# A change to a kernel

A Trainium2 kernel in Tile. Each change is traced through the code before it is run; then its result is given, and at the end why.

## The inputs

From the reference program:

~~~python
D_MODEL = 1024
BATCH = 1
SEQ = 512
DEPTH = 2
F32 = jnp.float32
NEG = -1e30
LN_EPS = 1e-5
RMS_EPS = 1e-6
DN_ALPHA = (2.0 * DEPTH) ** 0.25
DN_BETA = (8.0 * DEPTH) ** -0.25
A_HEADS = 4
A_DK = 128
A_DV = 128
A_CHUNK = 64
A_KW = A_HEADS * A_DK
A_VW = A_HEADS * A_DV
B_WIDTH = 512
B_GROUP = 16
B_GROUPS = B_WIDTH // B_GROUP
B_STATE = 64
DT_MIN = 1e-3
DT_MAX = 1e-1
HEAD_DIM = 64
C_HEADS = 8
C_KV = 2
WINDOW = 128
D_HEADS = 8
D_KV = 2
MOBA_BLOCK = 256
MOBA_TOPK = 3
MOBA_QCHUNK = 64
C_QW = C_HEADS * HEAD_DIM
C_KVW = C_KV * HEAD_DIM
D_QW = D_HEADS * HEAD_DIM
D_KVW = D_KV * HEAD_DIM
EV_IN = 2 * A_KW + 2 * A_VW + B_WIDTH
EV_MIX = A_VW + B_WIDTH
OD_IN = C_QW + 2 * C_KVW + D_QW + 2 * D_KVW
OD_MIX = C_QW + D_QW
N_GROUPS = 4
EXP_PER_GROUP = 4
N_EXPERTS = N_GROUPS * EXP_PER_GROUP
EXP_HIDDEN = 256
EXP_TOPK = 2
kernel_name = 'hybrid_hgrn2_s5_swa_moba_hmoe'
~~~

The reference program's inputs, by name, type and shape:

~~~text
x: float32 [1, 512, 1024]
hgrn_lb_logits: float32 [3, 512]
ev_w_in: float32 [1, 1024, 2560]
ev_a_norm: float32 [1, 512]
ev_s5_a_re: float32 [1, 32, 64]
ev_s5_a_im: float32 [1, 32, 64]
ev_s5_log_dt: float32 [1, 32]
ev_s5_b_re: float32 [1, 32, 64, 16]
ev_s5_b_im: float32 [1, 32, 64, 16]
ev_s5_c_re: float32 [1, 32, 16, 64]
ev_s5_c_im: float32 [1, 32, 16, 64]
ev_s5_d: float32 [1, 512]
ev_s5_w_glu: float32 [1, 512, 1024]
ev_w_out: float32 [1, 1024, 1024]
od_w_in: float32 [1, 1024, 1536]
od_sinks: float32 [1, 8]
od_w_out: float32 [1, 1024, 1024]
ln1_g: float32 [2, 1024]
ln1_b: float32 [2, 1024]
moe_w_group: float32 [2, 1024, 4]
moe_b_group: float32 [2, 4]
moe_w_expert: float32 [2, 1024, 16]
moe_b_expert: float32 [2, 16]
moe_w_gate_up: float32 [2, 16, 1024, 512]
moe_w_down: float32 [2, 16, 256, 1024]
ln2_g: float32 [2, 1024]
ln2_b: float32 [2, 1024]
~~~

## The kernel

This version passes the check below. Parts that the changes do not touch are left out, as marked.

~~~python
from contextlib import ExitStack
from itertools import islice
import concourse.bass as bass
import concourse.tile as tile
from concourse import mybir
from concourse.masks import make_identity
F32 = mybir.dt.float32
F32R = mybir.dt.float32r
BF = mybir.dt.bfloat16
I32 = mybir.dt.int32
U8 = mybir.dt.uint8
AF = mybir.ActivationFunctionType
# ... lines 13 to 23 left out
NOV = 7
NTILE = NEXP + NOV
# ... lines 26 to 31 left out
YB = 1, 2, 2, 5, 0
# ... lines 33 to 132 left out
class Trunk:
    def __init__(self, tc, ctx, ins, out, dbg=None):
        self.tc, self.nc, self.I, self.out, self.dbg = tc, tc.nc, ins, out, dbg or {}
        pool = lambda name, **k: ctx.enter_context(tc.tile_pool(name=name, **k))
        self.cst = pool("cst", bufs=1)
        self.up = pool("up", bufs=NUNIT)
# ... lines 139 to 152 left out
        return self.up.tile([128, 2048], dt, name="u")
# ... lines 154 to 251 left out
        I, st, nc = self.I, self.st, self.nc
# ... lines 253 to 352 left out
    def even(self, x):
        nc, tc, I = self.nc, self.tc, self.I
        with ExitStack() as es:
# ... lines 356 to 386 left out
            def values():
# ... lines 388 to 392 left out
                W = [self.chunk(c["v"] + i, 1 - i) for i in range(2)]
# ... lines 394 to 400 left out
                for i in range(2, 4):
                    W = self.chunk(c["v"] + i)
# ... lines 403 to 481 left out
        nc, hg, I = self.nc, self.hg, self.I
# ... lines 483 to 579 left out
        nc, s5, I = self.nc, self.s5, self.I
# ... lines 581 to 588 left out
        nc, s5, I = self.nc, self.s5, self.I
# ... lines 590 to 640 left out
        nc, s5, I = self.nc, self.s5, self.I
# ... lines 642 to 711 left out
        at = lambda i: [w[:, :, i - 1] for w in self.pw]
# ... lines 713 to 776 left out
        return t
    def s5_inputs(self, q):
        G = self.nc.gpsimd
        t1, t2, u1, u2 = self.s5_powers(self.Bb, q, 1, 3, "v")
        for g in range(2):
            sl = blk(g, 64)
            for i in range(2):
                G.tensor_copy(self.VT[i][sl, :, 3, g, :], self.Bb[i][sl, 4 * q:4 * q + 4, :])
            G.tensor_tensor(self.VT[0][sl, :, 2::-1, g, :], t1[sl], t2[sl], op=SUB)
            G.tensor_tensor(self.VT[1][sl, :, 2::-1, g, :], u1[sl], u2[sl], op=ADD)
    def s5_outputs(self, q):
        G, EP = self.nc.gpsimd, self.EPs[q % 2]
        t1, t2, u1, u2 = self.s5_powers(self.C, q, 1, 4, "e")
        G.tensor_tensor(u1, u1, u2, op=ADD)
        for g in range(2):
            sl = blk(g, 64)
            G.tensor_copy(EP[0][sl, :, 0, g, :], self.C[0][sl, 4 * q:4 * q + 4, :])
            G.tensor_scalar(EP[1][sl, :, 0, g, :], self.C[1][sl, 4 * q:4 * q + 4, :], -1.0, None, op0=MUL)
            G.tensor_tensor(EP[0][sl, :, 1:5, g, :], t1[sl], t2[sl], op=SUB)
            G.tensor_scalar(EP[1][sl, :, 1:5, g, :], u1[sl], -1.0, None, op0=MUL)
    def s5_batches(self, U, tabs):
        nc, s5, I = self.nc, self.s5, self.I
        Vv = nc.vector
        big = lambda nm: s5.tile([128, 4, 128], F32, name=nm)
        Y = U.rearrange("c r j g n -> c r j (g n)")
        f2 = lambda a: a.rearrange("p r c -> p (r c)")
        for q in range(4):
            ps, EP = slice(4 * q, 4 * q + 4), self.EPs[q % 2]
            Vm = []
            for i in range(2):
                tp = self.tp()
                for r in range(4):
                    nc.tensor.transpose(tp[:, blk(r)], self.VT[i][:, r].rearrange("p j g n -> p (j g n)"), self.idf)
                v = big(f"V{i}")
                nc.scalar.copy(v, tp.rearrange("p (r f) -> p r f", r=4))
                Vm.append(v)
            tp = self.tp()
            for r in range(4):
                nc.tensor.transpose(tp[:, blk(r)], U[:, 4 * q + r].rearrange("c j g n -> c (j g n)"), self.idf)
            ut = big("ut")
            nc.scalar.copy(ut, tp.rearrange("p (r f) -> p r f", r=4))
            nc.gpsimd.tensor_mul(Y[:, ps], Y[:, ps],
                                 self.dp[:, ps].rearrange("c r g n -> c r (g n)").unsqueeze(2).to_broadcast([128, 4, 4, 32]))
            nc.gpsimd.tensor_copy(self.R4[:, :, 1:128], self.r4[:, ps].unsqueeze(2).to_broadcast([128, 4, 127]))
            tm = self.tp()
            for r in range(4):
                for i in range(2):
                    nc.tensor.matmul(tm[0:32, blk(r)], self.BB[i][:, 4 * q + r].rearrange("p g n -> p (g n)"),
                                     EP[i][:, r, 0:4].rearrange("p k g n -> p (k g n)"),
                                     start=i == 0, stop=i == 1)
            tmv = tm.rearrange("p (r k f) -> p r k f", r=4, k=4)
            for j in range(4):
                nc.scalar.copy(self.MM[blk(j, 32), :, j:4, :], tmv[0:32, :, 0:4 - j, :])
            if q < 3:
                self.s5_inputs(q + 1)
                self.s5_outputs(q + 1)
            run_all(tabs)
            Tc, Ts = self.Tc[:, ps], self.Ts[:, ps]
            yield YB[0]
            dps = []
            for i in range(2):
                d = self.sd()
                for r in range(4):
                    nc.tensor.matmul(d[:, blk(r)], Vm[i][:, r, :], ut[:, r, :], start=True, stop=True)
                dps.append(d.rearrange("p (r c) -> p r c", r=4))
            g1, g2, h1, h2 = big("g1"), big("g2"), big("h1"), big("h2")
            Vv.tensor_mul(g1, dps[0], Tc)
            Vv.tensor_mul(h1, dps[1], Ts)
            Vv.tensor_mul(g2, dps[1], Tc)
            Vv.tensor_mul(h2, dps[0], Ts)
            Vv.tensor_add(g1, g1, h1)
            Vv.tensor_sub(g2, g2, h2)
            yield YB[1]
            Vv.tensor_tensor_scan(f2(h1), f2(self.R4), f2(g1), 0.0, op0=MUL, op1=ADD)
            Vv.tensor_tensor_scan(f2(h2), f2(self.R4), f2(g2), 0.0, op0=MUL, op1=ADD)
            a, b = slice(0, 127), slice(1, 128)
            Vv.tensor_mul(g1[:, :, a], h1[:, :, a], Tc[:, :, a])
            Vv.tensor_mul(g2[:, :, a], h2[:, :, a], Ts[:, :, a])
            yield YB[2]
            Vv.tensor_sub(self.H[0][:, :, b], g1[:, :, a], g2[:, :, a])
            Vv.tensor_mul(g1[:, :, a], h1[:, :, a], Ts[:, :, a])
            Vv.tensor_mul(g2[:, :, a], h2[:, :, a], Tc[:, :, a])
            Vv.tensor_add(self.H[1][:, :, b], g1[:, :, a], g2[:, :, a])
            yield YB[3]
            yp = self.sd()
            for r in range(4):
                o = yp[:, blk(r)]
                nc.tensor.matmul(o, ut[:, r, :], self.MM[:, r].rearrange("p l f -> p (l f)"), start=True, stop=False)
                for i in range(2):
                    nc.tensor.matmul(o, self.H[i][:, r, :], EP[i][:, r, 1:5].rearrange("p k g n -> p (k g n)"),
                                     start=False, stop=i == 1)
            Vv.tensor_add(Y[:, ps], Y[:, ps], yp.rearrange("c (r l f) -> c r l f", r=4, l=4))
            yield YB[4] if q < 3 else 3
        self.Y = Y
    def glu_prep(self, U):
        nc = self.nc
        Y = self.Y
        Yg = self.unit4(F32)
        for l in range(4):
            nc.scalar.activation(Yg[:, l].rearrange("c (g r n) -> c r g n", g=2, n=16),
                                 Y[:, :, l].rearrange("c r (g n) -> c r g n", g=2), AF.Gelu_apprx_tanh)
        yield 2
        self.gh, self.gl = self.unit4(), self.unit4()
        for fb in range(4):
            tp = self.tp()
            for l in range(4):
                nc.tensor.transpose(tp[:, blk(l)], Yg[:, l, blk(fb)], self.idf)
            v = lambda t: t[:, fb, :].rearrange("p (c l) -> p l c", l=4)
            self.hilo(tp.rearrange("p (l c) -> p l c", l=4), v(self.gh), v(self.gl))
            yield 1
    def glu(self):
        nc = self.nc
        W = [self.st.get(self.c["glu"] + k, 3 - k) for k in range(4)]
        self.zh, self.zl = self.unit4(), self.unit4()
        for fb in range(4):
            z = []
            for half in range(2):
                a = self.acc()
                s = blk(4 * half + fb)
                for k in range(4):
                    self.mm3(a, W[k][0][:, s], W[k][1][:, s], self.gh[:, k, :], self.gl[:, k, :], k == 0, k == 3)
                z.append(a)
                yield
            if fb == 1:
                self.st.split_upto(self.c["glu"] + 4)
            sg = self.hg.tile([128, 512], F32, name="sg", bufs=2)
            nc.scalar.activation(sg, z[1], AF.Sigmoid)
            zz = self.hg.tile([128, 512], F32, name="zz", bufs=2)
            nc.vector.tensor_mul(zz, z[0], sg)
            self.hilo(zz, self.zh[:, fb, :], self.zl[:, fb, :])
    def wo_start(self, layer):
        self.wacc = [self.acc() for _ in range(NT)]
    def mixk(self, layer, i):
        first = layer == 0
        h, l = (self.zh, self.zl) if (i < 4) == first else (self.yh, self.yl)
        return h[:, i % 4, :], l[:, i % 4, :]
    def wo_k(self, layer, h, chunks):
        for c in chunks:
            hi, lo = self.chunk(self.c[f"wo{layer}{h}"] + c)
            for tt in range(NT):
                for kk in range(2):
                    i = 2 * c + kk
                    mh, ml = self.mixk(layer, i)
                    self.mm3(self.wacc[tt], mh[:, blk(tt)], ml[:, blk(tt)], hi[:, kk], lo[:, kk], i == 0, i == 7)
                yield
    def wo_finish(self, layer, x):
        nc, mo, I = self.nc, self.mo, self.I
        V = nc.vector
        res, mv, sts, rs = [], [], [], []
        for tt in range(NT):
            r = mo.tile([128, D], F32, name="row", bufs=self.nrow)
            if layer == 0:
                nc.sync.dma_start(r, x[blk(tt), :])
            res.append(r)
        wg, we = [mo.tile([128, KD, n], F32, name="wr" + str(n), bufs=1) for n in (4, 16)]
        q = nc.sync
        for h in range(2):
            q.dma_start(wg[:, blk(h, 4)], I["moe_w_group"][layer][blk(h, 512)].rearrange("(p j) e -> p j e", p=128))
            q.dma_start(we[:, blk(h, 4)], I["moe_w_expert"][layer][blk(h, 512)].rearrange("(p j) e -> p j e", p=128))
        self.lnparams(I["ln1_g"][layer], I["ln1_b"][layer], q)
        bg = mo.tile([128, 2, KD], F32, name="bg", bufs=1)
        for i, nm in enumerate(("ln1_b", "ln1_g")):
            for h in range(2):
                q.dma_start(bg[:, i, blk(h, 4)], I[nm][layer][blk(h, 512)].rearrange("(p j) -> p j", p=128))
        bb = mo.tile([128, 20], F32, name="bb", bufs=1)
        q.dma_start(bb[:, 0:4], I["moe_b_group"][layer].rearrange("(o e) -> o e", o=1).to_broadcast([128, 4]))
        q.dma_start(bb[:, 4:20], I["moe_b_expert"][layer].rearrange("(o e) -> o e", o=1).to_broadcast([128, 16]))
# ... lines 944 to 957 left out
        W = [self.chunk(self.c[f"wo{layer}1"] + c, 3 - c) for c in range(4)]
# ... lines 959 to 1012 left out
        at = {}
# ... lines 1014 to 1042 left out
        nc, tc, I, c = self.nc, self.tc, self.I, self.c
        with ExitStack() as es:
            at = self.at = es.enter_context(tc.tile_pool(name="at", bufs=1))
# ... lines 1046 to 1076 left out
    def attention_side(self, put):
# ... lines 1078 to 1084 left out
        W = []
# ... lines 1086 to 1109 left out
        for h in range(2):
            W = [self.chunk(c["wo10"] + 2 * h + i, 1 - i) for i in range(2)]
# ... lines 1112 to 1188 left out
    def att_scores(self, job, d):
        nc, at = self.nc, self.at
        m, tt, g, p = job
        k0 = max(0, tt - 1) if m == 0 else 0
        W = (tt + 1 - k0) * 128
# ... lines 1194 to 1268 left out
    def router(self, layer, lg, between):
# ... lines 1270 to 1361 left out
        be, z, tl = t([8]), t([8]), t([8])
        V.reduce_sum(be, pe.rearrange("p e q -> p q e"), axis=AX.X)
        V.reciprocal(w, w)
        V.scalar_tensor_tensor(z, be, 15.0, eidq, op0=ADD, op1=SUB)
# ... lines 1366 to 1387 left out
        oe, oi = t([NOV, 16]), t([8])
        V.tensor_tensor(oe, io.unsqueeze(1).to_broadcast([128, NOV, 16]),
                        self.iof[:, 0:NOV].unsqueeze(2).to_broadcast([128, NOV, 16]), op=ALU.is_le)
        V.reduce_sum(oi[:, 0:NOV], oe, axis=AX.X)
        V.tensor_copy(self.oint[:, 7:8], io[:, 15:16])
        V.tensor_scalar(self.oint[:, 0:NOV], oi[:, 0:NOV], 15.0, None, op0=ALU.min)
# ... lines 1394 to 1457 left out
    def moe(self, layer, lg, between, start, before, after, finish):
        nc, tc, mo, I = self.nc, self.tc, self.mo, self.I
# ... lines 1460 to 1490 left out
        products(0, (2, 3), xt)
        self.gather(ORD[4])
        hh = self.hidden(ORD[0], hp)
        for e in range(NEXP):
            more = e + 1 < NEXP
            if e + 5 <= NEXP + 1:
                self.gather(ORD[e + 5] if e + 5 < NEXP else e + 5)
            if e:
                scatter()
            if more:
                xt = xn
                products(e + 1, (0,), xt)
            ht = self.hiddenT(hh)
            if e == 0:
                run_all(router)
            if more:
                products(e + 1, (1,), xt)
                if e + 2 < NEXP:
                    xn = self.xgT(ORD[e + 2])
                products(e + 1, (2, 3), xt)
                hh = self.hidden(ORD[e + 1], hp)
            if e == 0:
                start()
            if e == 1 and stay:
                nc.gpsimd.memset(ylast, 0.0)
                nc.gpsimd.memset(tok, -1.0)
            if e == 2:
                self.lnparams(I["ln2_g"][layer], I["ln2_b"][layer], nc.gpsimd)
            if e == 3:
                nov = nc.values_load(self.oint[0:1, 7:8], min_val=0, max_val=NOV)
                oex = [nc.values_load(self.oint[0:1, o:o + 1], engines=[mybir.EngineType.SP], min_val=0, max_val=NEXP - 1)
                       for o in range(NOV)]
            scatter = self.down(ORD[e], ht, lambda k: st.get(c + k))
            c += 2
        scatter()
        gu, dn = I["moe_w_gate_up"][layer], I["moe_w_down"][layer]
        def load(o, u):
            r = self.rx.tile([128, 2048], F32, name="rx") if u < 2 else self.unit(F32)
            ex = bass.ds(oex[o], 1)
            if u < 2:
                nc.sync.dma_start(r.rearrange("p (k f) -> p k f", k=4),
                                  gu[ex, blk(u, 512), :].rearrange("o (p k) f -> p (o k) f", k=4))
            else:
                nc.sync.dma_start(r.rearrange("p (k f) -> p k f", k=2), dn[ex].rearrange("o (p k) f -> p (o k) f", k=2))
            return r
        def part(r, i, pool=False):
            t = self.unit(F32R).rearrange("p (s f) -> p s f", s=2)
            self.hilo(r[:, blk(i % 2, 1024)], t[:, 0], t[:, 1], pool)
            return t
        first = [load(0, u) for u in range(3)]
        before()
        def overflow(o, r0, W, xt):
            s = NEXP + o
            if o and stay:
                self.scatter(s - 1, ylast)
            if o == 0:
                r0, r1, r2 = first
                W = [part(r0, i) for i in range(2)]
                xt = self.xgT(s)
            else:
                r1, r2 = load(o, 1), load(o, 2)
            if o + 1 < NOV:
                r0 = load(o + 1, 0)
            W += [part(r1, 2), part(r1, 3), part(r2, 4), part(r2, 5)]
            hp = self.acc()
            for i in range(4):
                self.gate_up(hp, xt, i, *[W[i][:, j].rearrange("p (k f) -> p k f", k=2) for j in range(2)])
            hh = self.hidden(s, hp)
            if o + 1 < NOV:
                xt = self.xgT(s + 1)
            if o + 2 < NOV:
                self.gather(s + 2)
            ht = self.hiddenT(hh)
            Wd = W[4:]
            if o + 1 < NOV:
                W = [part(r0, i) for i in range(2)]
            scatter = self.down(s, ht, lambda k: (Wd[k][:, 0], Wd[k][:, 1]), ylast if stay else None)
            if stay:
                nc.gpsimd.tensor_copy(tok, self.toki[:, s:s + 1])
            else:
                scatter()
            return r0, W, xt
        state = None, None, None
        for o in range(NOV):
            with tc.If(nov > o):
                state = overflow(o, *state)
        rows = []
        mv = mo.tile([128, NT, 2], F32, name="bnmv4", bufs=1)
        for tt in range(NT):
            r = mo.tile([128, D], F32, name="row", bufs=self.nrow)
            self.after(nc.sync.dma_start(r, self.yd[blk(tt), :]), *self.sc[-4:])
            rows.append(r)
        after()
        V = nc.vector
        g, b = self.lnp
        t = lambda nm: mo.tile([128, NT], F32, name=nm, bufs=1)
        rs, sm, ss = t("lnrs"), t("lnsm"), t("lnss")
        nm = t("lnnm")
        def stats(tt):
            s = mo.tile([128, 2, 6], F32, name="bnst", bufs=4)
            for h in range(2):
                self.ln_stats(s, rows[tt], h)
            V.bn_aggr(mv[:, tt, :], s)
            return mv[:, tt, 0:1], SUB
        def sums(tt):
            nc.scalar.activation(self.xg[tt - 2], rows[tt], AF.Identity, accum_out=sm[:, tt:tt + 1])
        def means():
            V.tensor_scalar(nm[:, 2:4], sm[:, 2:4], -1.0 / D, None, op0=MUL)
        def squares(tt):
            nc.scalar.activation(self.xg[tt - 2], rows[tt], AF.Square, bias=nm[:, tt:tt + 1], accum_out=ss[:, tt:tt + 1])
        def scale(a, z):
            s = slice(a, z)
            if a < 2:
                yield from self.rsqrt_steps(rs[:, s], mv[:, s, 1], z - a, mo)
            else:
                yield from self.rsqrt_steps(rs[:, s], ss[:, s], z - a, mo, of=D)
        def norm(tt):
            r = rows[tt]
            m, op = (mv[:, tt, 0:1], SUB) if tt < 2 else (nm[:, tt:tt + 1], ADD)
            V.scalar_tensor_tensor(r, r, m, g, op0=op, op1=MUL)
            V.scalar_tensor_tensor(r, r, rs[:, tt:tt + 1], b, op0=MUL, op1=ADD)
        if layer == 0:
            stats(0)
            run_all(scale(0, 1))
            norm(0)
            stats(1)
            finish(0, rows[0])
            sums(2)
            sums(3)
            run_all(scale(1, 2))
            means()
            norm(1)
            squares(2)
            squares(3)
            run_all(scale(2, 4))
            finish(1, rows[1])
            for tt in (2, 3):
                norm(tt)
                finish(tt, rows[tt])
        else:
            y = self.unit(F32R).rearrange("p (s f) -> p s f", s=2)
            oh = self.unit4()[:, :, 0:128]
            V.tensor_scalar(t4, self.b128, -1.0, tok, op0=MUL, op1=ADD)
            V.tensor_tensor(oh, self.iof.unsqueeze(1).to_broadcast([128, NT, 128]), t4.unsqueeze(2).to_broadcast([128, NT, 128]),
                            op=ALU.is_equal)
            for c in range(2):
                self.hilo(ylast[:, blk(c, 512)], y[:, 0, blk(c, 512)], y[:, 1, blk(c, 512)])
            S = [[f() for _ in range(2)] for f in (self.sd, self.tp, self.acc, self.acc)]
            sh = mo.tile([128, NT, 2], F32, name="lnsh", bufs=1)
            def own(tt):
                for c in range(2):
                    nc.tensor.matmul(S[tt][c], self.idf, rows[tt][:, blk(c, 512)], start=True, stop=False)
            def add(tt):
                for c in range(2):
                    for i in range(2):
                        nc.tensor.matmul(S[tt][c], oh[:, tt, :], y[:, i, blk(c, 512)], start=False, stop=i == 1)
            def first_pass(tt, c):
                V.scalar_tensor_tensor(rows[tt][:, blk(c, 512)], S[tt][c], mv[:, tt, 0:1], g[:, blk(c, 512)], op0=SUB, op1=MUL)
            def second_pass(tt):
                V.scalar_tensor_tensor(rows[tt], rows[tt], rs[:, tt:tt + 1], b, op0=MUL, op1=ADD)
                finish(tt, rows[tt])
            def bn(tt):
                s = mo.tile([128, 2, 6], F32, name="bnst", bufs=4)
                for h in range(2):
                    V.bn_stats(s[:, h, :], S[tt][h])
                V.bn_aggr(mv[:, tt, :], s)
            def passes(tt, z):
                for c in range(2):
                    first_pass(tt, c)
# ... lines 1660 to 1684 left out
        nc, tc, I = self.nc, self.tc, self.I
# ... lines 1686 to 1738 left out
~~~

## The check

Each version is built for the chip and then run in the instruction-level simulator with its race detector on. The run must end, and the outputs must be finite and agree with the reference within bounds. A version can fail by a data race, a semaphore race, a deadlock, NaN or inf, wrong values, a read of memory that it has not written, or a refusal by the build. The simulator fills memory that was never written with NaN and refuses most reads of bytes that still belong to an earlier tile. Tile gives a tile its slot at its first write; tiles of one tag take their slots in the order in which the code first writes them, while other ready work may be reordered; a deadlock over slots is found when the kernel is built.

## Change 1, to the kernel above

~~~diff
--- before.py
+++ after.py
@@ -1571,9 +1571,13 @@
                 scatter()
             return r0, W, xt
         state = None, None, None
-        for o in range(NOV):
-            with tc.If(nov > o):
-                state = overflow(o, *state)
+        with tc.If(nov > 0):
+            state = overflow(0, *state)
+        with tc.If(nov > 1):
+            state = overflow(1, *state)
+            for o in range(2, NOV):
+                with tc.If(nov > o):
+                    state = overflow(o, *state)
         rows = []
         mv = mo.tile([128, NT, 2], F32, name="bnmv4", bufs=1)
         for tt in range(NT):
~~~

### Trace

1. One hunk. The loop `for o in range(NOV): with tc.If(nov > o): state = overflow(o, *state)` becomes three parts:
- `tc.If(nov > 0)` around `overflow(0)`;
- `tc.If(nov > 1)` around `overflow(1)` and a Python loop for o = 2..6;
- an inner `tc.If(nov > o)` around each of those five calls.

The body of `overflow`, its tags (`u`, `rx`, the PSUM tiles), shapes and indices stay. What alters is the nesting of branches, and with it which scheduling unit holds the instructions.

2. Are all seven calls still emitted once, in order? `NOV = 7`: the first line emits 0, the second 1, and `range(2, NOV)` emits 2, 3, 4, 5, 6. The `state` tuple passes 0→1→2→...→6 as before. `overflow(0, None, None, None)` takes its `o == 0` arm, which sets `W` and `xt` and unpacks `first`. For o = 1, `r0, W, xt` come from call 0. No name is unbound at trace time.

3. Is the same set executed for each run-time `nov`?
- nov = 0: both outer branches are skipped, as before.
- nov = 1: only call 0 runs; the single skip of `nov > 1` covers 1..6, all of whose conditions were false.
- nov = 2: calls 0 and 1 run, and each inner test 2 > 2, 2 > 3, ... is false.
- nov = 4: calls 0..3 run; 4 > 4 fails.
- nov = 7: all run.

Since nov > o with o ≥ 2 implies nov > 1, the enclosing test removes no call. `nov` is bounded by `min_val=0, max_val=NOV`.

4. Does a call read a tile whose writer was skipped? Call 2 reads `W` halves written in call 1 by `W = [part(r0, i) for i in range(2)]`, and `xt` from `self.xgT(s + 1)`. Call 1 runs whenever call 2 does. The gathered rows for s = 18 come from `self.gather(s + 2)` in call 0; those for 16 and 17 come from the main loop (`e + 5 <= NEXP + 1` gives e = 11 and 12). Call 6 loads no further weights, because `o + 1 < NOV` is false. Every read has its writer on the taken path.

5. Can slots now deadlock? First writes to `u` and `rx` keep their order: call 1's `load(1, 1)`, `load(1, 2)`, `load(2, 0)`, the parts, then call 2's. A call's last readers of an older `W` are `gate_up` and `down` in that call. A slot awaited in inner block 2 is freed by accesses in call 1's body, ahead of it in program order, or in earlier blocks. Nothing that call 1 needs is released inside a later inner block: `r0`, `W` and `xt` made in call 1 are consumed in call 2, and no slot request of call 1 is written after them. Hence the order that fitted flat also exists nested. `NUNIT`'s value is left out, but the demand does not grow.

6. Could semaphore counts go wrong on a skipped path? Tile emits every semaphore here, and an If is a discrete scheduling unit. Its loop primitive built as a cascade of nested ifs shows that nesting is a supported form. The balancing for a skipped outer branch must include its inner blocks; the Trainium skill does not say how that is done. No hand-written wait sits in the hunk.

7. What reads results after the branches? `self.after(nc.sync.dma_start(r, self.yd[blk(tt), :]), *self.sc[-4:])` names scatter instructions. With `scatter()` immediate (not `stay`), the last calls' scatters now lie in inner blocks, two levels deep instead of one. With `stay`, call o issues `self.scatter(s - 1, ylast)`, and `ylast` and `tok` are read after all branches. Is the order lost when an inner block is skipped? The skip leaves no scatter to wait for. When it is taken, the producer lies inside the outer unit, which precedes the readers. The bodies of `after` and `scatter` are left out.

8. For nov = 0 or 1 with `stay`: `nc.gpsimd.memset(ylast, 0.0)` and `nc.gpsimd.memset(tok, -1.0)` at e = 1 cover the final reads, so the skipped outer branch leaves no NaN. Operands are unchanged, so engine rules and space stay as they were. `oex[o]` is loaded on SP outside all branches, so its registers hold valid values inside the nesting.

9. Weighing: execution, tile contents and slot order agree for every `nov`. The riskiest new access is the `yd` read that depends on scatters two branches deep, with the whole outer unit standing before it. What remains is a small risk of a builder hang over nested blocks. The forecast is a pass.

Verdict before the run: it passes the check (chance of passing: 74 in 100).

### Result

The version deadlocked.

~~~text
DeadlockException: Deadlock detected!
Tile u_4689 (needed by I-4686, BassTileConditionalBlock from kernel.py::1576) is waiting for a slot of tag 'u' (without tag= or offset=, a tile's tag is its name) of pool 'up' (bufs=13); only 5 of that tag's slots are held (by u_4565, u_4568, u_4636, u_4660, u_4663), but this control-flow block can't start until as many are free as its body uses.
If the tiles on a line above must be live at the same time, raise bufs= for their tag or give some of them another tag.
  line 1739, in kernel: with _tile.TileContext(nc) as tc:
~~~

## Trying a fix

The message names the block of line 1576, the new `with tc.If(nov > 1):`. Its body starts only when enough `u` slots are free; 5 of 13 are held, so it needs more than the 8 left. A call o from 1 to 5 takes one `u` for `load(o, 2)`, four for parts 2 to 5 and two for the next call's `W`, and likely one in `xgT`. Flat, that fits. Nested, the incoming `W` pair stays held over the whole outer unit, while call 1's new pair is live beside inner block 2's own demand: about 3 plus 8. Step 5 missed this. The repair must stop `W` crossing block boundaries. Building it from `load(o, 0)` inside its own call does so and keeps the nesting; raising `bufs` would need space that the printed lines do not show.

~~~diff
--- before.py
+++ after.py
@@ -1549,7 +1549,6 @@
                 xt = self.xgT(s)
             else:
-                r1, r2 = load(o, 1), load(o, 2)
-            if o + 1 < NOV:
-                r0 = load(o + 1, 0)
+                r0, r1, r2 = [load(o, u) for u in range(3)]
+                W = [part(r0, i) for i in range(2)]
             W += [part(r1, 2), part(r1, 3), part(r2, 4), part(r2, 5)]
             hp = self.acc()
@@ -1563,6 +1562,4 @@
             ht = self.hiddenT(hh)
             Wd = W[4:]
-            if o + 1 < NOV:
-                W = [part(r0, i) for i in range(2)]
             scatter = self.down(s, ht, lambda k: (Wd[k][:, 0], Wd[k][:, 1]), ylast if stay else None)
             if stay:
~~~

Without the `W` pair, likely 3 of the 5 slots stay held and 10 are free. Call 1 writes 8 `u` tiles at most, and inner block 2 needs 8 beside one crossing `xt`, about 9. The `rx` demand of a call stays at two tiles, and none crosses a block any more. The values are the same. What remains is how nested demand is counted, and other tags, such as those inside the left-out helpers, whose shortage this message may hide. Chance of passing: 66 in 100.

The patched version deadlocked.

~~~text
DeadlockException: Deadlock detected!
Tile u_4683 (needed by I-4678, BassTileConditionalBlock from kernel.py::1573) is waiting for a slot of tag 'u' (without tag= or offset=, a tile's tag is its name) of pool 'up' (bufs=13); only 3 of that tag's slots are held (by u_4565, u_4568, u_4634), but this control-flow block can't start until as many are free as its body uses.
If the tiles on a line above must be live at the same time, raise bufs= for their tag or give some of them another tag.
  line 1736, in kernel: with _tile.TileContext(nc) as tc:
~~~

### A second try, on top of the first

The first patch fell short. It took the `W` pair out: held `u` slots fell from 5 to 3, yet the outer block, now at line 1573, still needs more than the 10 free. So the count of live tiles was too low. The likely rule is that every `u` tile the unit allocates counts, with no reuse credited across nested bodies. Calls 1 to 6 each make seven (`load(o, 2)` and six parts), 42 in all, which pass 13 even before `xgT`. The flat blocks fit, with a likely eight each. The repair is to allocate less inside the unit. Four part tiles made once serve all calls, parts 4 and 5 taking tiles 0 and 1 after `gate_up`. Later loads refill the `rx` tiles of `first`, and `load(o, 2)` reuses the first of them.

~~~diff
--- before.py
+++ after.py
@@ -1525,6 +1525,7 @@
         scatter()
         gu, dn = I["moe_w_gate_up"][layer], I["moe_w_down"][layer]
-        def load(o, u):
-            r = self.rx.tile([128, 2048], F32, name="rx") if u < 2 else self.unit(F32)
+        def load(o, u, r=None):
+            if r is None:
+                r = self.rx.tile([128, 2048], F32, name="rx") if u < 2 else self.unit(F32)
             ex = bass.ds(oex[o], 1)
             if u < 2:
@@ -1534,6 +1535,7 @@
                 nc.sync.dma_start(r.rearrange("p (k f) -> p k f", k=2), dn[ex].rearrange("o (p k) f -> p (o k) f", k=2))
             return r
+        fixed = [self.unit(F32R).rearrange("p (s f) -> p s f", s=2) for _ in range(4)]
         def part(r, i, pool=False):
-            t = self.unit(F32R).rearrange("p (s f) -> p s f", s=2)
+            t = fixed[i % 4]
             self.hilo(r[:, blk(i % 2, 1024)], t[:, 0], t[:, 1], pool)
             return t
@@ -1549,7 +1551,8 @@
                 xt = self.xgT(s)
             else:
-                r0, r1, r2 = [load(o, u) for u in range(3)]
+                r0, r1 = [load(o, u, first[u]) for u in range(2)]
                 W = [part(r0, i) for i in range(2)]
-            W += [part(r1, 2), part(r1, 3), part(r2, 4), part(r2, 5)]
+                r2 = load(o, 2, r0)
+            W += [part(r1, 2), part(r1, 3)]
             hp = self.acc()
             for i in range(4):
@@ -1561,5 +1564,5 @@
                 self.gather(s + 2)
             ht = self.hiddenT(hh)
-            Wd = W[4:]
+            Wd = [part(r2, 4), part(r2, 5)]
             scatter = self.down(s, ht, lambda k: (Wd[k][:, 0], Wd[k][:, 1]), ylast if stay else None)
             if stay:
~~~

At the outer block 3 + 4 slots are held and 6 are free, against likely five `xgT` tiles inside, so even a count without reuse fits. The `rx` tag is no longer requested there. Every rewrite follows its last reader in program order, and Tile makes it wait. The risks are a helper that takes more `u` slots than supposed, and another tag whose shortage the message did not list, in SBUF or in PSUM. Chance of passing: 64 in 100.

The patched version passed the check.

The run confirms, in the simulator and not on a chip, that four shared part tiles and the refilled `first` tiles cure the slot deadlock with the nesting kept. The counting rule and `xgT`'s slot are guesses. Given up: next-call weight prefetch, and parts 4 and 5 ahead of `gate_up`. "None crosses a block" is false: `first`'s `rx` tiles enter block 0. "A likely eight each" misses call 0, whose parts alone are eight.

## Why change 1 failed

The deciding rule comes from the message: a control-flow block starts only when its body's slots are free. It fits how Tile treats an `If`: everything inside is scheduled as one discrete unit.

Before the change each call was a block of its own. Its slots, but for the two `W` halves and whatever else it handed on, could return before the next block began. Tiles carried into a block cannot be freed by waiting for it.

How the builder counts reuse inside a body is not printed. The second run shows that dropping the carried `W` pair was not enough, and the third that making the part tiles once, with `load(o, 2)` moved from a `u` tile to a refilled `rx` tile, was.

On a chip. The build stops while the instructions are being ordered, so no program exists and nothing reaches a chip.

The trace in hindsight. Step 5 went wrong: "the order that fitted flat also exists nested" and "the demand does not grow". It looked at how slots pass from tile to tile in program order, and not at how many must be free when the block starts. Step 6 itself says that "an If is a discrete scheduling unit", but that was never applied to slots.

Counting `u` requests per block would have shown the growth: in the printed lines 7 for call 1 alone against 40 for calls 1 to 6, since call 6 takes 5. One such tile is `[128, 2048]`, 8 KiB per partition in float32, so 40 come to 320 KiB, while the Trainium skill gives about 208 KiB usable. So giving every request its own slot was never open. The patched version makes the requests fewer instead.

Step 5 looked for a tile that call 1 awaits from a later block, but the wait is the outer block's own, before call 1 starts. It was also wrong that the `r0` made in call 1 is consumed in call 2: call 1 itself consumes it in `part(r0, i)`, and call 2 replaces `r0` before any use.

To carry over. When a change moves several conditional calls under one `tc.If`, add up the tiles of each tag that the whole new body requests, and set that sum against `bufs` less the slots held when the block starts. A sum within the number of slots free when the block starts fits. A larger one is a warning and not yet a proof, since the counting of reuse inside a body is not printed. An order that fits as separate blocks need not fit as one.
